# A change to a kernel

A Trainium2 kernel in raw Bass. Each change is traced through the code before it is run; then its result is given, and at the end why.

## The inputs

From the reference program:

~~~python
D_MODEL = 1024
BATCH = 1
SEQ = 512
DEPTH = 1
DEC_BATCH = 8
DEC_SEQ = 1
PAST_LEN = 4096
PAGE_SIZE = 128
MIX = D_MODEL
RET_WIDTH = MIX // 2
RET_HEADS = 4
RET_DK = RET_WIDTH // RET_HEADS
RET_DV = RET_WIDTH // RET_HEADS
RET_CHUNK = 128
CONV_WIDTH = MIX - RET_WIDTH
CONV_K = 3
IN_COLS = 4 * RET_WIDTH + 3 * CONV_WIDTH
ROPE_BASE = 10000.0
PEER_HEADS = 8
PEER_NKEYS = 128
PEER_NEXPERTS = PEER_NKEYS * PEER_NKEYS
PEER_DKEY = 256
PEER_HALF = PEER_DKEY // 2
PEER_TOPK = 16
PEER_BLOCK = 128
N_MOD = 6
EPS = 1e-6
kernel_name = "hybrid_retention_shortconv_peer_step"
_drawn_inputs = setup_inputs
def setup_inputs(seed: int = 0) -> dict:
    key = jax.random.key(seed)
    ks = jax.random.split(key, 24)
    f32 = jnp.float32
    nrm = lambda k, shape, s: jax.random.normal(k, shape, f32) * s
    D = D_MODEL
    return {
        "x_prompt": nrm(ks[0], (BATCH, SEQ, D), 1.0),
        "x_sample": nrm(ks[1], (DEC_BATCH, DEC_SEQ, D), 1.0),
        "c_prompt": nrm(ks[2], (BATCH, D), 1.0),
        "c_sample": nrm(ks[3], (DEC_BATCH, D), 1.0),
        "state_ret": nrm(ks[4], (DEPTH, DEC_BATCH, RET_HEADS, RET_DK, RET_DV), 0.5),
        "cache_conv": nrm(ks[5], (DEPTH, DEC_BATCH, CONV_K - 1, CONV_WIDTH), 1.0),
        "w_ada": nrm(ks[6], (DEPTH, D, N_MOD * D), 0.5 * D ** -0.5),
        "b_ada": nrm(ks[7], (DEPTH, N_MOD * D), 0.01),
        "g_pre1": 1.0 + nrm(ks[8], (DEPTH, D), 0.05),
        "g_post1": 1.0 + nrm(ks[9], (DEPTH, D), 0.05),
        "g_pre2": 1.0 + nrm(ks[10], (DEPTH, D), 0.05),
        "g_post2": 1.0 + nrm(ks[11], (DEPTH, D), 0.05),
        "w_in": nrm(ks[12], (DEPTH, D, IN_COLS), D ** -0.5),
        "w_out": nrm(ks[13], (DEPTH, MIX, D), MIX ** -0.5),
        "conv_w": nrm(ks[14], (DEPTH, CONV_K, CONV_WIDTH), CONV_K ** -0.5),
        "conv_b": nrm(ks[15], (DEPTH, CONV_WIDTH), 0.01),
        "w_q": nrm(ks[16], (DEPTH, D, PEER_HEADS * PEER_DKEY), D ** -0.5),
        "sub_keys": nrm(ks[17], (DEPTH, PEER_HEADS, 2, PEER_NKEYS, PEER_HALF), PEER_HALF ** -0.5),
        "u_tab": nrm(ks[18], (DEPTH, PEER_NEXPERTS, D), D ** -0.5),
        "v_tab": nrm(ks[19], (DEPTH, PEER_NEXPERTS, D), PEER_HEADS ** -0.5),
    }
def setup_inputs(seed=0):
    import zlib
    import numpy as np
    out = dict(_drawn_inputs(seed))
    spreads = {}
    factors = {'g_post2': 3.875, 'conv_b': 3.468}
    for name, (base, spread) in spreads.items():
        noise = np.random.default_rng([zlib.crc32(name.encode()), seed]).standard_normal(out[name].shape)
        drawn = base * np.exp(spread * noise) if base else spread * noise
        out[name] = __import__('jax').numpy.asarray(drawn.astype(out[name].dtype))
    for name, factor in factors.items():
        out[name] = (out[name] * factor).astype(out[name].dtype)
    return out
~~~

## The kernel

This version passes the check below. Parts that the changes do not touch are left out, as marked.

~~~python
from contextlib import ExitStack
import numpy as np
import concourse.bass as bass
from concourse import mybir
F32 = mybir.dt.float32
F32R = mybir.dt.float32r
U32 = mybir.dt.uint32
ALU = mybir.AluOpType
ACT = mybir.ActivationFunctionType
AX = mybir.AxisListType
P = 128
D = 1024
KD = D // P
SEQ = 512
NS = 8
T = SEQ + NS
TH = T // 2
# ... lines 18 to 21 left out
EPS = 1e-6
# ... lines 23 to 25 left out
PH = 8
NK = 128
TOPK = 16
HK = PH * TOPK
TT = 112
TILES = -(-T // TT)
ND = (TILES - 1) * TT
TG = T - ND
# ... lines 34 to 52 left out
def build(nc, xT, cT, w_ada, b_ada, gains, w_in, w_out, w_q, keysT, utab, vtab, s0, conv_s, conv_w,
# ... lines 54 to 56 left out
    with outer:
        def sb(stack, name, shape, dt=F32, side="left"):
            return stack.enter_context(nc.sbuf_tensor(name, shape, dt, side=side))
        def sem(name):
            return outer.enter_context(nc.semaphore(name))
# ... lines 62 to 66 left out
        co = sb(outer, "co", [P, 4, KD, 1 + NS])
        tsm = sb(outer, "tsm", [P, KD, NS])
        rs = sb(outer, "rs", [P, T])
        ones, ident, iota = cst[:, 0, :], cst[:, 1, :], cst[:, 2, :]
        ps = outer.enter_context(nc.psum_tensor("ps", [P, 8, 512], F32))
        def pair(n):
            return ps[:, 2 * n:2 * n + 2, 0:TH]
        def halves(ap):
            return ap.rearrange("p (a b) -> p a b", a=2)
        def residual(note, await_step, m, slot, x_ok):
            rs_of_samples = rs[:, SEQ:T].unsqueeze(1).to_broadcast([P, KD, NS])
            await_step(note(nc.vector.tensor_tensor(tsm[:], m[:, :, SEQ:T], rs_of_samples, ALU.mult)))
            await_step(note(nc.vector.tensor_tensor(tsm[:], tsm[:], co[:, slot, :, 1:1 + NS], ALU.mult)))
            nc.vector.tensor_tensor(x[:, :, SEQ:T], x[:, :, SEQ:T], tsm[:], ALU.add)
            scaled = []
            for k in range(KD + 1):
                if k < KD:
                    scaled.append(note(nc.vector.tensor_tensor(m[:, k, 0:SEQ], m[:, k, 0:SEQ], rs[:, 0:SEQ],
                                                               ALU.mult)))
                if k:
                    await_step(scaled[k - 1])
                    nc.vector.scalar_tensor_tensor(
                        x[:, k - 1, 0:SEQ], m[:, k - 1, 0:SEQ], co[:, slot, k - 1, 0:1], x[:, k - 1, 0:SEQ],
                        ALU.mult, ALU.add).then_inc(x_ok, 1)
# ... lines 91 to 94 left out
        io = dict(xT=xT, cT=cT, b_ada=b_ada, gains=gains, keysT=keysT, utab=utab, vtab=vtab, s0=s0,
# ... lines 96 to 99 left out
        mixer_stage(nc, sem, sb, pair, halves, residual, on_chip, hh, hl, qp, io,
                    {ADA: w_ada, WIN: w_in, WOUT: w_out, WQ: w_q})
        io["ahead"] = ahead_dram
        peer_stage(nc, sem, sb, pair, halves, residual, on_chip, hh, hl, packed, qp, io)
def mixer_stage(nc, sem, sb, pair, halves, residual, on_chip, hh, hl, qp, io, w_dram):
    x, h, mod, cst, gain, co, tsm, rs, ps = on_chip
    ones, ident = cst[:, 0, :], cst[:, 1, :]
    stack = ExitStack()
    with stack:
# ... lines 109 to 128 left out
        both = sb(stack, "both", [2 * (1 + NS), 1 + NS])
# ... lines 130 to 229 left out
        with nc.Block() as block:
            @block.sync
            def _(sp):
                sp.dma_start(cs[:], io["cT"]).then_inc(in_c, 16)
                def load(n):
                    kind, at = order[n]
                    if n >= NSLOT:
                        last = n - NSLOT
                        if last in split:
                            sp.wait_ge(wl_ok, split.index(last) + 1)
                        else:
                            sp.wait_ge(mod_mm, rows_at[last] + 1)
                    sp.dma_start(wr[:, n % NSLOT], w_dram[kind][at]).then_inc(w_slot[n % NSLOT], 16)
                load(0)
                sp.dma_start(x[:], io["xT"]).then_inc(in_x, 16)
                sp.dma_start(cst[:], io["consts"]).then_inc(in_cst, 16)
                for n in range(1, NSLOT):
                    load(n)
                for dst, name in ((bad[:], "b_ada"), (gain[:], "gains"), (cw[:], "conv_w"),
                                  (exs[:, :, 0:CK - 1, :], "conv_s"), (kde[:], "kdecay")):
                    sp.dma_start(dst, io[name]).then_inc(in_misc, 16)
                for n in range(NSLOT, len(order)):
                    load(n)
                    c = n - OUT_AT
                    if c == 0:
                        sp.wait_ge(blank_ok, 1)
                    if 0 <= c < CLEARS:
# ... lines 257 to 259 left out
                        sp.dma_start(io["gates"][g:g + size, :, i * wide:(i + 1) * wide]
                                     .rearrange("g p c a t -> p g (c a t)"),
                                     blank[:].unsqueeze(1).to_broadcast([P, size, TT * GB // 2])).then_inc(io["cleared"], 16)
                    if n == ROWS_1 + 2:
                        sp.dma_start(tg[:], io["trig"]).then_inc(in_trig, 16)
                    if n == ROWS_1 + 6:
                        for hd in range(2):
                            sp.dma_start(dec[:, hd, :], io["decay"][hd]).then_inc(in_dec[hd], 16)
                        sp.dma_start(state, io["s0"]).then_inc(in_state, 16)
                    if n == ROWS_1 + 14:
                        sp.wait_ge(rot_mul, 2 * RH)
                        sp.dma_start(sel, io["starts"]).then_inc(in_sel, 16)
            @block.tensor
            def _(pe):
                done = [0]
# ... lines 275 to 467 left out
            def _(act):
# ... lines 469 to 478 left out
                def high(i):
# ... lines 480 to 483 left out
                    nc.scalar.activation(wh[:, i % 2], wr[:, n % NSLOT], ACT.Copy).then_inc(wh_ok, 1)
                def root(n):
                    act.wait_ge(ms_ok, n)
                    nc.scalar.activation(rs[:], rs[:], ACT.Sqrt).then_inc(rt_ok, 1)
                def high_h(n, shift):
                    base = (n - 1) * (1 + KD)
                    act.wait_ge(hk_ok, base + 1)
                    nc.scalar.activation(hh[:, :, SEQ:T], tsm[:], ACT.Copy).then_inc(hh_ok, 1)
# ... lines 492 to 498 left out
                nc.scalar.activation(cp[:, :, 0:1 + NS], cs[:], ACT.Copy).then_inc(chi_ok, 1)
                high(0)
                act.wait_ge(in_x, 16)
                nc.scalar.activation(mix[:], x[:], ACT.Square).then_inc(sq_ok, 1)
# ... lines 503 to 510 left out
                for i in range(N_IN):
                    if i + 1 < N_IN:
                        high(IN_AT + i + 1)
                    if i == V_AT + 1:
                        act.wait_ge(v_mm, 2)
                        nc.scalar.activation(vt[:], ps[:, 0:CHUNKS, :], ACT.Copy).then_inc(v_ok, 1)
                        nc.scalar.activation(vs[:], ps[:, CHUNKS, :], ACT.Copy).then_inc(v_ok, 1)
# ... lines 518 to 531 left out
                nc.scalar.activation(hh[:, RH:KD], mix[:, RH:KD], ACT.Copy).then_inc(hc_ok, 1)
                high(HEADS_AT + 1)
                act.wait_ge(in_misc, 16 * 5)
                for hd in range(RH):
# ... lines 536 to 538 left out
                    for c in range(CHUNKS):
                        nc.scalar.activation(kd[:, c, :], ps[:, 4, c * P:(c + 1) * P], ACT.Copy,
                                             scale=kde[:, hd, c:c + 1]).then_inc(kd_ok, 1)
# ... lines 542 to 545 left out
                    nc.scalar.activation(qk[:, 1, hd, 0:SEQ], ps[:, 5, :], ACT.Copy).then_inc(o_ok, 1)
                    act.wait_ge(st_mm, hd + 1)
                    nc.scalar.activation(so[:, hd, :], ps[:, 6, 0:P], ACT.Copy).then_inc(st_ok, 1)
# ... lines 549 to 553 left out
                nc.scalar.activation(qk[:, 1, :, SEQ:T], ps[:, 2, 0:RH * NS].rearrange("p (h b) -> p h b", h=RH),
                                     ACT.Copy).then_inc(o_ok, 1)
                def high_rows(hd):
                    act.wait_ge(ret_ok, hd + 1)
                    nc.scalar.activation(hh[:, hd], mix[:, hd], ACT.Copy).then_inc(hh_ok, 1)
                for hd in range(RH):
# ... lines 560 to 564 left out
                    nc.scalar.activation(t1, qk[:, 1, hd, :], ACT.Square).then_inc(oq_ok, 1)
                    act.wait_ge(ve_ok, hd + 1)
                    nc.scalar.activation(t2, t2, ACT.Sqrt).then_inc(sd_ok, 1)
# ... lines 568 to 573 left out
                for b in range(KD):
# ... lines 575 to 578 left out
                    nc.scalar.activation(halves(mix[:, b, :]), pair((M0 + b) % RING), ACT.Square).then_inc(m_ok, 1)
                root(2)
                copy_rows(2)
                for k in range(KD):
                    act.wait_ge(x1_ok, k + 1)
                    nc.scalar.activation(mix[:, k], x[:, k], ACT.Square).then_inc(sq_ok, 1)
# ... lines 585 to 590 left out
                for b in range(2 * PH):
# ... lines 592 to 594 left out
                    nc.scalar.activation(halves(qp[:, b, :]), pair((Q2 + b) % RING), ACT.Copy).then_inc(qp_ok, 1)
                act.wait_ge(qp_ok, 2 * PH)
            @block.gpsimd
            def _(pool):
                nc.gpsimd.memset(ext[:, :, 0:CK - 1], 0.0).then_inc(zero_ok, 1)
                nc.gpsimd.memset(blank[:], 0.0).then_inc(blank_ok, 1)
                for n in range(2 * RH):
                    pool.wait_ge(rot_mul, n + 1)
                    nc.gpsimd.tensor_tensor(qk[:, n // RH, n % RH, :], mix[:, n % 2, :], mix[:, 2 + n % 2, :],
                                            ALU.add).then_inc(rot_ok, 1)
# ... lines 605 to 610 left out
                pool.dma_start(io["conv_p"], ext[:, :, SEQ:SEQ + CK - 1]).then_inc(stored, 16)
                pool.dma_start(io["conv_so"], exs[:, :, 1:CK, :]).then_inc(stored, 16)
# ... lines 613 to 615 left out
                for hd in range(2, RH):
                    pool.wait_ge(pr_ok, CHUNKS * (hd - 1))
                    pool.dma_start(dec[:, hd % 2, :], io["decay"][hd]).then_inc(in_dec[hd], 16)
                pool.wait_ge(st_ok, RH)
                pool.dma_start(io["ret_p"], so[:]).then_inc(stored, 16)
                pool.wait_ge(sn_ok, NS)
                pool.dma_start(io["ret_s"], state).then_inc(stored, 16)
                pool.wait_ge(stored, 16 * 4)
            @block.vector
            def _(dve):
                done = [0]
# ... lines 627 to 630 left out
                def await_step(n):
                    dve.wait_ge(steps, n)
                def link(ins):
                    await_step(note(ins))
# ... lines 635 to 660 left out
                def modulated(n, slot, shift, first_high):
# ... lines 662 to 664 left out
                    nc.vector.tensor_tensor(tsm[:], tsm[:], mod[:, shift * KD:(shift + 1) * KD, 1:1 + NS],
                                            ALU.add).then_inc(hk_ok, 1)
                    for k in range(KD + 2):
                        if k < KD:
                            nc.vector.scalar_tensor_tensor(h[:, k, 0:SEQ], x[:, k, 0:SEQ], co[:, slot, k, 0:1],
                                                           rs[:, 0:SEQ], ALU.mult, ALU.mult).then_inc(hk_ok, 1)
# ... lines 671 to 674 left out
                        if k >= 2:
                            dve.wait_ge(hh_ok, first_high + k)
                            nc.vector.scalar_tensor_tensor(
                                hl[:, k - 2, 0:SEQ], h[:, k - 2, 0:SEQ], mod[:, shift * KD + k - 2, 0:1],
                                hh[:, k - 2, 0:SEQ].bitcast(F32), ALU.add, ALU.subtract).then_inc(hl_ok, 1)
# ... lines 680 to 683 left out
                nc.vector.tensor_tensor(both[:], ident[0:2 * (1 + NS), 0:1 + NS],
                                        ident[0:2 * (1 + NS), 1 + NS:2 * (1 + NS)], ALU.add).then_inc(both_ok, 1)
# ... lines 686 to 696 left out
                for i in range(N_IN):
# ... lines 698 to 713 left out
                    if V_AT + 6 <= i < V_AT + 8:
                        dve.wait_ge(zero_ok, 1)
                        for b in range(WB * (i - V_AT - 6), WB * (i - V_AT - 5)):
# ... lines 717 to 723 left out
                            nc.vector.tensor_tensor(exs[:, b, CK - 1, :], xv[:, 1, SEQ - TH:TH],
                                                    c[:, SEQ:T], ALU.mult).then_inc(u_ok, 1)
                    if i >= V_AT + 8:
                        dve.wait_ge(u_ok, RH)
                        for j in range(CK):
                            for b in range(WB * (i - V_AT - 8), WB * (i - V_AT - 7)):
                                y = mix[:, RH + b, :]
                                for tap, out in ((ext[:, b, j:j + SEQ], y[:, 0:SEQ]), (exs[:, b, j, :], y[:, SEQ:T])):
# ... lines 732 to 734 left out
                                    else:
                                        last = nc.vector.scalar_tensor_tensor(out, tap, cw[:, b, j:j + 1], out,
                                                                              ALU.mult, ALU.add)
                            link(last)
                        for b in range(WB * (i - V_AT - 8), WB * (i - V_AT - 7)):
                            y = halves(mix[:, RH + b, :])
                            dve.wait_ge(proj_mm, B0 + b + 1)
                            nc.vector.tensor_tensor(y, pair((B0 + b) % RING), y, ALU.mult).then_inc(conv_ok, 1)
                low(HEADS_AT)
                for hd in range(RH):
# ... lines 745 to 747 left out
                    for c in range(CHUNKS):
                        dve.wait_ge(sc_mm, CHUNKS * hd + c + 1)
                        nc.vector.tensor_tensor(pr[:, c, 0:SEQ - c * P], ps[:, c, 0:SEQ - c * P],
                                                dec[:, hd % 2, 0:SEQ - c * P], ALU.mult).then_inc(pr_ok, 1)
# ... lines 752 to 754 left out
                for b in range(NS):
                    dve.wait_ge(vb_mm, b + 1)
                    for hd in range(RH):
                        last = nc.vector.scalar_tensor_tensor(
                            state[:, b, hd, :], ps[:, b % 2, hd * P:(hd + 1) * P],
                            qk[:, 1, hd, SEQ + b:SEQ + b + 1], state[:, b, hd, :], ALU.mult, ALU.add)
# ... lines 761 to 765 left out
                for hd in range(RH):
                    o = qk[:, 1, hd, :]
                    dve.wait_ge(mu_mm, hd + 1)
                    nc.vector.scalar_tensor_tensor(halves(o), pair(0), -1.0 / P, halves(o), ALU.mult, ALU.add)\
# ... lines 770 to 773 left out
                    nc.vector.tensor_scalar(halves(t2), pair(1), 1.0 / P, EPS, ALU.mult, ALU.add)\
                        .then_inc(ve_ok, 1)
                    dve.wait_ge(sd_ok, hd + 1)
                    link(nc.vector.reciprocal(t2, t2))
# ... lines 778 to 784 left out
                for i in range(1, D // WC):
                    low(OUT_AT + i)
                inverse_rms(2)
                residual(note, await_step, scr, 1, x1_ok)
# ... lines 789 to 795 left out
def peer_stage(nc, sem, sb, pair, halves, residual, on_chip, hh, hl, packed, qp, io):
    x, h, mod, cst, gain, co, tsm, rs, ps = on_chip
    ones, ident, iota = cst[:, 0, :], cst[:, 1, :], cst[:, 2, :]
# ... lines 799 to 805 left out
    PARTS = GB
# ... lines 807 to 825 left out
        last = -(-(c + 1) * CH // OH)
        return next(m for m in range(NK) if batches(m) >= last) + 6
    def summed(n):
        return 0 if n < G0 else min(HK, -(-(n - G0 + 1) * HK // (NK - G0 - 1)))
    stack, early = ExitStack(), ExitStack()
    with stack:
# ... lines 832 to 834 left out
        a = sb(stack, "a", [P, NA, T])
# ... lines 836 to 838 left out
        gate = sb(stack, "gate", [TT, TILES, HK])
        where = sb(stack, "where", [TT, TILES, HK], U32)
        row = sb(stack, "row", [TT, HK], U32)
        token = sb(stack, "token", [P, 2])
        on_q = qp[:].rearrange("p j t -> p (j t)")
        vg = on_q[0:TG, 0:NG * D].rearrange("p (n d) -> p n d", n=NG)
        packed.close()
        pairs = sb(stack, "pairs", [P, NP, 2, D], F32, "right")
# ... lines 847 to 863 left out
        posf = sb(early, "posf", [TT, HK])
        start = sb(early, "start", [TT, HK])
        over = sb(early, "over", [TT, HK])
        ex = sb(early, "ex", [TT, PH, TOPK])
        den = sb(early, "den", [TT, PH])
        pick = sb(early, "pick", [TT, 2, HK])
        spread = sb(early, "spread", [TT, SPREAD, 2, HK])
        flat = over
        quarter = start[:].bitcast(U32)
        pt = sb(early, "pt", [P, SPREAD, 3, TT])
        ga, eq = (on_q[:, n * NE * OH * P:(n + 1) * NE * OH * P].rearrange("p (e t n) -> p e t n", e=NE, t=OH)
                  for n in range(2))
        stage = sb(early, "stage", [P, 2, NK, CH])
        early.close()
        aa = sb(stack, "aa", [P, NV, GB, ND])
        gt = sb(stack, "gt", [P, NV, NCH, GB, CH])
        ch = sb(stack, "ch", [P, NL, ND], F32R)
# ... lines 881 to 888 stand in the diff
        uh_ok = sem("uh_ok")
        ul_ok = sem("ul_ok")
        w_mm = sem("w_mm")
        a_ok = sem("a_ok")
        a_kept = [sem(f"a_kept{n}") for n in range(NA)]
        s_mm = sem("s_mm")
        s_ok = sem("s_ok")
# ... lines 896 to 905 left out
        g_ok = sem("gate_ok")
        kept = [sem(f"kept{c}") for c in range(2)]
        aa_in = [sem(f"aa_in{n}") for n in range(NV)]
        g_in = [sem(f"g_in{n}") for n in range(NV)]
        c_ok = sem("c_ok")
        ch_ok = sem("ch_ok")
        cl_ok = sem("cl_ok")
# ... lines 913 to 924 stand in the diff
        products = io["ahead"].rearrange("n p t -> (n p t)")
        rows_of_a = products.rearrange("(g p t) -> g p t", p=P, t=GB * T)
        with nc.Block() as block:
            @block.sync
            def _(sp):
                def load(m):
                    if m >= NW:
                        sp.wait_ge(ul_ok, m - NW + 1)
                    src = io["utab"][m].rearrange("p k e -> p (k e)") if m < NK else io["vtab"][:, m - NK, :]
                    sp.dma_start(us[:, m % NW], src).then_inc(w_in[m % NW], 16)
                def load_pair(j):
                    if j < FIRST_PAIR + NP:
                        sp.wait_ge(w_mm, NK)
                    else:
                        sp.wait_ge(ul_ok, NK + 2 * (j - NP + 1))
                    for part in range(PARTS):
                        n, at = divmod(part, PARTS // 2)
                        columns = slice(at * 2 * D // PARTS, (at + 1) * 2 * D // PARTS)
                        sp.dma_start(pairs[:, j % NP, n, columns], io["vtab"][:, 2 * j + n, columns])\
                            .then_inc(v_in[j % NP], 16)
                def keep(m):
                    to, at = rows_of_a[m // GB], m % GB
                    sp.wait_ge(a_ok, m + 1)
                    for low, high, base in ((0, ND, 0), (ND, T, GB * ND)):
                        width = high - low
                        sp.dma_start(to[:, base + at * width:base + (at + 1) * width], a[:, m % NA, low:high])\
                            .then_inc(a_kept[m % NA], 16)
                def store(c):
                    sp.wait_ge(g_ok, -(-(c + 1) * CH // OH))
                    sp.dma_start(io["gates"][:, :, SCATTERED * TT // CH + c].rearrange("g p a t -> p g (a t)"),
                                 stage[:, c % 2].rearrange("p (g a) t -> p g (a t)", a=GB)).then_inc(kept[c % 2], 16)
                def coefficients(q):
                    if q == 0:
                        for i in range(SCATTERED):
                            sp.wait_ge(scattered[i], 16 * HK)
                        for c in range(2):
                            sp.wait_ge(kept[c], 16 * (SPREAD * TT // CH // 2))
                    if q >= NV:
                        sp.wait_ge(cl_ok, (q - NV + 1) * GB)
                    for n in range(GB * q, GB * (q + 1)):
                        sp.wait_ge(*stored(n))
                    for at in range(PARTS):
                        sp.dma_start(aa[:, q % NV, at], rows_of_a[q][:, at * ND:(at + 1) * ND])\
                            .then_inc(aa_in[q % NV], 16)
                    for at in range(PARTS):
                        some = slice(at * NCH // PARTS, (at + 1) * NCH // PARTS)
                        sp.dma_start(gt[:, q % NV, some], io["gates"][q, :, some]).then_inc(g_in[q % NV], 16)
                load(0)
                sp.dma_start(keys[:], io["keysT"]).then_inc(in_keys, 16)
# ... lines 974 to 983 left out
                for m in range(NK + 2 * FIRST_PAIR - 6, NK):
                    keep(m)
                for j in range(FIRST_PAIR, FIRST_PAIR + NP):
                    load_pair(j)
                for n in range(NK):
                    q, j = (n + 2) // GB + NV - 1, n // 2 + NP
                    if n % GB == GB - 2 and NV <= q < NGRP:
# ... lines 991 to 1000 stand in the diff
                    tile = slice(i * TT, min(T, (i + 1) * TT))
                    rows = tile.stop - tile.start
                    for m in range(first, past):
                        if i or m >= 2:
                            pe.wait_ge(s_ok, i * 4 + m - 1)
                        for j in range(4 * m, 4 * m + 4):
                            last = nc.tensor.matmul(ps[0:rows, m % 2, (j % 4) * NK:(j % 4 + 1) * NK], qp[:, j, tile],
                                                    keys[:, j, :], start=True, stop=True)
                        last.then_inc(s_mm, 1)
                def turn():
                    pe.wait_ge(pick_ok, TILES - 1)
                    pe.wait_ge(s_ok, 4 * TILES)
                    for i in range(SPREAD):
                        for j in range(3):
                            src = gate[:, SCATTERED + i, :] if j == 2 else spread[:, i, j, :]
                            last = nc.tensor.transpose(ps[:, i, j * TT:(j + 1) * TT], src, ident[0:TT, 0:TT])
                        last.then_inc(pt_mm, 1)
                def matrices(b):
# ... lines 1019 to 1023 left out
                    for t in range(OH):
                        last = nc.tensor.matmul(ps[:, b % 2, t * P:(t + 1) * P], ga[:, b % NE, t, :],
# ... lines 1026 to 1029 left out
                for m in range(NK):
# ... lines 1031 to 1033 left out
                    out = pair(1 + m % 3)
                    for k in range(KD):
                        hi, lo = (w[:, m % NH, k * P:(k + 1) * P] for w in (uh, ul))
                        for q, (w, r) in enumerate(((hi, hl), (hi, hh), (lo, hh))):
                            for half in range(2):
                                last = nc.tensor.matmul(out[:, half, :], w, r[:, k, half * TH:(half + 1) * TH],
# ... lines 1040 to 1053 left out
                for n in range(NK):
                    m = NK + n
                    pe.wait_ge(ul_ok, m + 1)
                    pe.wait_ge(cl_ok, n + 1)
                    for k in range(KD):
                        hi, lo = (w[:, m % NH, k * P:(k + 1) * P] for w in (uh, ul))
                        for q, (w, r) in enumerate(((hi, cl), (hi, ch), (lo, ch))):
                            last = nc.tensor.matmul(ps[:, k, 0:ND], w, r[:, n % NL, :],
                                                    start=(n == 0 and q == 0), stop=(n == NK - 1 and q == 2))
                        if n == NK - 1:
# ... lines 1064 to 1084 stand in the diff
                    act.wait_ge(*landed(m))
                    if m >= NH:
                        act.wait_ge(w_mm, m - NH + 1)
                    nc.scalar.activation(uh[:, m % NH], raw(m), ACT.Copy).then_inc(uh_ok, 1)
                def gelu(m):
                    act.wait_ge(w_mm, m + 1)
                    if m >= NA:
                        act.wait_ge(*stored(m - NA))
                    nc.scalar.activation(halves(a[:, m % NA]), pair(1 + m % 3), ACT.Gelu_apprx_tanh).then_inc(a_ok, 1)
                def scores(i, first, past):
                    if i and first == 0:
                        act.wait_ge(pick_ok, i)
                    for m in range(first, past):
                        act.wait_ge(s_mm, i * 4 + m + 1)
                        rows = min(TT, T - i * TT)
                        nc.scalar.activation(s[0:rows, 4 * m:4 * m + 4, :], ps[0:rows, m % 2, :]
                                             .rearrange("p (j n) -> p j n", n=NK), ACT.Copy).then_inc(s_ok, 1)
# ... lines 1102 to 1104 left out
                def copied(b):
                    act.wait_ge(g_mm, b + 1)
                    at, gates = b * OH, ps[:, b % 2, :].rearrange("p (t n) -> p t n", t=OH)
                    while at < (b + 1) * OH:
# ... lines 1109 to 1112 left out
                        last = nc.scalar.activation(
                            stage[:, c % 2, :, at - c * CH:upto - c * CH].rearrange("p n t -> p t n"),
                            gates[:, at - b * OH:upto - b * OH, :], ACT.Copy)
                        at = upto
                    last.then_inc(g_ok, 1)
                def high_coefficients(n):
# ... lines 1119 to 1121 left out
                    nc.scalar.activation(ch[:, n % NL], aa[:, n // GB % NV, n % GB], ACT.Copy).then_inc(ch_ok, 1)
# ... lines 1123 to 1125 left out
                for m in range(LAST):
# ... lines 1127 to 1132 left out
                    if m == B0 - 1:
                        for i in range(SPREAD):
                            act.wait_ge(pt_mm, i + 1)
                            nc.scalar.activation(pt[:, i], ps[:, i, 0:3 * TT].rearrange("p (j t) -> p j t", j=3),
                                                 ACT.Copy).then_inc(pt_ok, 1)
                    for i in range(TILES):
                        if i and m == score_block(i):
                            scores(i, 0, 2)
                        if i and m == score_block(i) + 1:
                            scores(i, 2, 4)
                        if m == exp_block(i):
# ... lines 1144 to 1161 stand in the diff
                words = products.unsqueeze(1)
                values = io["vtab"].rearrange("a b d -> (a b) d")
                pool.wait_ge(io["cleared"], 16 * CLEARS)
                for i, hd in [(0, hd) for hd in range(4)] + [(1 - n % 2, n // 2 + 4 * (n % 2)) for n in range(PH)]\
                        + [(1, hd) for hd in range(4, PH)]:
                    pool.wait_ge(pick_ok, i + 1)
                    if hd:
                        pool.wait_ge(scattered[i], 16 * TOPK * hd)
                    for r in range(hd * TOPK, (hd + 1) * TOPK):
                        nc.gpsimd.indirect_dma_start(
                            out=gates, out_offset=bass.IndirectOffsetOnAxis(ap=where[:, i, r:r + 1], axis=0),
                            in_=gate[:, i, r:r + 1], in_offset=None, compute_op=ALU.add).then_inc(scattered[i], 16)
# ... lines 1174 to 1177 left out
                for r in range(-GCH, HK):
                    if r + GCH < HK:
                        at = r + GCH
                        nc.gpsimd.indirect_dma_start(
                            out=ag[:, at:at + 1], out_offset=None, in_=words,
                            in_offset=bass.IndirectOffsetOnAxis(ap=where[0:TG, TILES - 1, at:at + 1], axis=0))\
                            .then_inc(ag_in[at // GCH], 16)
                    if r >= 0:
                        if r >= NG:
                            pool.wait_ge(fg_ok, r - NG + 1)
                        nc.gpsimd.indirect_dma_start(
# ... lines 1189 to 1194 stand in the diff
                lows = [0]
                calls = [0]
                sums = [0]
                def step(ins):
                    done[0] += 1
                    ins.then_inc(steps, 1)
                    return done[0]
                def await_step(n):
                    dve.wait_ge(steps, n)
                def settle():
                    dve.wait_ge(steps, done[0])
# ... lines 1206 to 1230 left out
                def choose(i):
                    sets = range(2 * PH)
                    calls[0] = 0
                    for j in sets:
# ... lines 1235 to 1238 left out
                        if j == 2 * PH - 1:
                            step(last)
                        between()
                    settle()
                    for j in sets:
                        last = nc.vector.match_replace(s2[:, j, :], top[:, j, 0:8], s[:, j, :], LOWEST)
                        if j == 2 * PH - 1:
                            step(last)
# ... lines 1247 to 1251 left out
                    for j in sets:
                        last = nc.vector.max(top[:, j, 8:16], s2[:, j, :])
                        if j == 2 * PH - 1:
                            step(last)
# ... lines 1256 to 1259 left out
                    while r < TOPK:
                        n = ROW.count(ROW[r])
                        w = ROW[r]
                        last = nc.vector.tensor_tensor(
                            cand[:, :, AT[r]:AT[r] + n * w].rearrange("p h (a b) -> p h a b", b=w),
                            both[:, 0, :, r:r + n].unsqueeze(3).to_broadcast([TT, PH, n, w]),
                            both[:, 1, :, 0:w].unsqueeze(2).to_broadcast([TT, PH, n, w]), ALU.add)
                        r += n
                    step(last)
# ... lines 1269 to 1271 left out
                    step(last)
# ... lines 1273 to 1276 left out
                    step(last)
                    step(nc.vector.tensor_copy(topf[:], topi[:]))
# ... lines 1279 to 1282 left out
                    step(last)
# ... lines 1284 to 1290 left out
                    step(last)
# ... lines 1292 to 1299 left out
                    step(last)
                    nc.vector.tensor_tensor(ex[:], best[:], best[:, :, 0:1].to_broadcast([TT, PH, TOPK]),
                                            ALU.subtract).then_inc(best_ok, 1)
                    settle()
                    step(nc.vector.tensor_copy(posf[:], pos[:].rearrange("p h k -> p (h k)")))
# ... lines 1305 to 1309 left out
                    nc.vector.tensor_scalar(over[:], posf[:], -float(AT[8]), 0.0, ALU.add, ALU.max)
                    step(nc.vector.tensor_tensor(work, posf[:].unsqueeze(2).to_broadcast([TT, HK, TOPK]),
                                                 starts.unsqueeze(1).to_broadcast([TT, HK, TOPK]), ALU.is_ge))
                    settle()
                    wide = work2[:, :, 0:8]
                    step(nc.vector.tensor_tensor(wide, work[:, :, 1:9],
                                                 widths.unsqueeze(1).to_broadcast([TT, HK, 8]), ALU.mult))
                    settle()
                    step(nc.vector.tensor_tensor(by_head(work), by_head(work),
                                                 diff[:].unsqueeze(2).to_broadcast(shape), ALU.mult))
                    step(nc.vector.tensor_reduce(start[:], wide, AX.X, ALU.add))
                    between(8)
                    await_step(done[0] - 1)
                    step(nc.vector.tensor_reduce(pick[:, 0, :], work, AX.X, ALU.add))
                    await_step(done[0] - 1)
                    step(nc.vector.tensor_tensor(start[:], start[:], over[:], ALU.add))
                    settle()
                    step(nc.vector.tensor_tensor(posf[:], posf[:], start[:], ALU.subtract))
                    settle()
                    step(nc.vector.tensor_tensor(work, posf[:].unsqueeze(2).to_broadcast([TT, HK, TOPK]),
                                                 iota[0:TT, 0:TOPK].unsqueeze(1).to_broadcast([TT, HK, TOPK]),
                                                 ALU.is_equal))
                    dve.wait_ge(ex_ok, i + 1)
                    step(nc.vector.tensor_reduce(den[:], ex[:], AX.X, ALU.add))
                    settle()
                    step(nc.vector.tensor_tensor(by_head(work), by_head(work),
                                                 keys_at[:, 1].unsqueeze(2).to_broadcast(shape), ALU.mult))
                    step(nc.vector.reciprocal(den[:], den[:]))
                    between(8)
                    settle()
                    nc.vector.tensor_tensor(gate[:, i, :].rearrange("p (h k) -> p h k", h=PH), ex[:],
                                            den[:].unsqueeze(2).to_broadcast([TT, PH, TOPK]), ALU.mult)
                    step(nc.vector.tensor_reduce(pick[:, 1, :], work, AX.X, ALU.add))
# ... lines 1343 to 1346 left out
                    step(nc.vector.tensor_scalar(quarter, pick[:, 1, :], 1.0 / GB, 0.625, ALU.mult, ALU.add))
                    if i == TILES - 1:
                        step(nc.vector.scalar_tensor_tensor(row[:], pick[:, 0, :], float(NK), pick[:, 1, :],
                                                            ALU.mult, ALU.add))
                    settle()
                    step(nc.vector.scalar_tensor_tensor(flat[:], quarter, float(P), pick[:, 0, :],
                                                        ALU.mult, ALU.add))
                    step(nc.vector.scalar_tensor_tensor(pick[:, 1, :], quarter, -float(GB), pick[:, 1, :],
                                                        ALU.mult, ALU.add))
                    settle()
                    wide, tall, base = (T, TG, GB * ND) if i == TILES - 1 else (ND, CH, i * TT * GB)
                    step(nc.vector.tensor_scalar(flat[:], flat[:], float(GB * wide),
                                                float(base + GB * tall - P * GB * wide), ALU.mult, ALU.add))
                    settle()
                    step(nc.vector.scalar_tensor_tensor(flat[:], pick[:, 1, :], float(tall), flat[:],
                                                        ALU.mult, ALU.add))
                    settle()
                    at = token[0:TT, 0:1] if i == TILES - 1 else token[0:TT, 1:2]
                    nc.vector.tensor_scalar(where[:, i, :], flat[:], at, None, ALU.add).then_inc(pick_ok, 1)
# ... lines 1366 to 1375 left out
                def gathered():
                    r = sums[0]
                    sums[0] += 1
                    if r % GCH == 0:
                        part = slice(r, r + GCH)
                        dve.wait_ge(ag_in[r // GCH], 16 * GCH)
                        step(nc.vector.tensor_tensor(ag[:, part], ag[:, part], gate[0:TG, TILES - 1, part], ALU.mult))
                        await_step(done[0])
                    dve.wait_ge(vg_in[r % NG], 16 * (r // NG + 1))
                    if r:
                        dve.wait_ge(fg_ok, r)
                    nc.vector.scalar_tensor_tensor(fg[:], vg[:, r % NG, :], ag[:, r:r + 1], fg[:],
                                                   ALU.mult, ALU.add).then_inc(fg_ok, 1)
                step(nc.vector.tensor_tensor(rs[:, 0:P], ident, iota, ALU.mult))
                await_step(done[0])
                step(nc.vector.tensor_reduce(token[:, 0:1], rs[:, 0:P], AX.X, ALU.add))
                await_step(done[0])
                step(nc.vector.tensor_scalar(token[:, 1:2], token[:, 0:1], float(CH), None, ALU.is_ge))
                for c in range(2, TT // CH):
                    await_step(done[0])
                    step(nc.vector.scalar_tensor_tensor(token[:, 1:2], token[:, 0:1], float(c * CH), token[:, 1:2],
                                                        ALU.is_ge, ALU.add))
                await_step(done[0])
                step(nc.vector.scalar_tensor_tensor(token[:, 1:2], token[:, 1:2], float((GB - 1) * CH), token[:, 0:1],
                                                    ALU.mult, ALU.add))
# ... lines 1401 to 1406 left out
                for m in range(lows[0], LAST):
                    n = m - NK
                    if n == -LEAD:
                        dve.wait_ge(kept[0], 16 * (SPREAD * TT // CH // 2))
                        dve.wait_ge(kept[1], 16 * (SPREAD * TT // CH // 2))
                        nc.vector.memset(fg[:], 0.0)
                    if 0 <= n + LEAD < NK:
                        coefficients(n + LEAD)
                    low()
                    if 0 <= n + 1 < NK:
# ... lines 1417 to 1434 stand in the diff
    f32 = np.float32
    a = {k: np.asarray(v) for k, v in inputs.items()}
    laid = {}
    def rows_to_partitions(m):
        return np.ascontiguousarray(m.reshape(-1, P, m.shape[-1]).transpose(1, 0, 2))
    def columns(w):
        return np.ascontiguousarray(w.reshape(KD, P, -1, WC).transpose(2, 1, 0, 3))
    tokens = np.concatenate([a["x_prompt"][0], a["x_sample"][:, 0]])
    laid["xT"] = rows_to_partitions(tokens.T)
    laid["cT"] = rows_to_partitions(np.concatenate([a["c_prompt"], a["c_sample"]]).T)
    laid["w_ada"] = columns(a["w_ada"][0])
    laid["b_ada"] = np.ascontiguousarray(a["b_ada"][0].reshape(-1, P).T)
    laid["gains"] = np.ascontiguousarray(
        np.stack([a[n][0].reshape(KD, P) for n in ("g_pre1", "g_post1", "g_pre2", "g_post2")]).transpose(2, 0, 1))
    laid["w_in"] = columns(a["w_in"][0])
    laid["w_out"] = columns(a["w_out"][0])
    laid["w_q"] = columns(a["w_q"][0])
    laid["keysT"] = np.ascontiguousarray(a["sub_keys"][0].reshape(2 * PH, NK, P).transpose(2, 0, 1))
    laid["utab"] = np.ascontiguousarray(a["u_tab"][0].reshape(NK, NK, KD, P).transpose(1, 3, 2, 0))
    laid["vtab"] = np.ascontiguousarray(a["v_tab"][0].reshape(NK, NK, D))
# ... lines 1455 to 1458 left out
    half = P // 2
    freqs = (f32(10000.0) ** (-np.arange(half, dtype=f32) / half)).astype(f32)
    where = np.concatenate([np.arange(SEQ), np.full(NS, PAST)]).astype(f32)
# ... lines 1462 to 1467 left out
    rel = np.arange(SEQ)[None, :] - np.arange(P)[:, None]
    laid["decay"] = np.where(rel >= 0, gamma[:, None, None] ** np.maximum(rel, 0), 0.0).astype(f32)
    age = SEQ - 1 - np.arange(SEQ).reshape(CHUNKS, P)
# ... lines 1471 to 1475 left out
    laid["consts"] = np.ascontiguousarray(np.stack(
        [np.ones((P, P)), np.eye(P), np.tile(np.arange(P), (P, 1)), rows]).transpose(1, 0, 2).astype(f32))
# ... lines 1478 to 1480 left out
    outs = {"yT": (P, KD, T), "ret_p": (P, RH, P), "conv_p": (P, RH, CK - 1), "ret_s": (P, NS, RH, P),
# ... lines 1482 to 1484 left out
    args["ahead_dram"] = nc.dram_tensor("ahead_dram", (AHEAD, P, T), F32, kind="Internal").ap()
    build(nc, **args)
    r = run_bass_kernel_spmd(nc, [laid], core_ids=[0]).results[0]
    y = r["yT"].transpose(2, 1, 0).reshape(T, D)
    return (y[None, :SEQ], y[SEQ:, None, :],
# ... lines 1490 to 1493 left out
~~~

## The check

Each version is built for the chip and then run in the instruction-level simulator with its race detector on. The run must end, and the outputs must be finite and agree with the reference within bounds. A version can fail by a data race, a semaphore race, a deadlock, NaN or inf, wrong values, a read of memory that it has not written, or a refusal by the build. The simulator fills memory that was never written with NaN and refuses most reads of bytes that still belong to an earlier tile. The race detector takes semaphore waits and drains, with what follows from them, as order. Queue order serves between TensorE's matmuls and transposes, except in the row-tile case below; on another engine it does not order a compute instruction's write after an earlier compute instruction's read, whatever the distance. It also counts as data races, when nothing orders them, two engines on one PSUM bank and 32-partition quadrant, reads included; two matmuls from different row tiles of one tiling mode into one bank and quadrant; and two Pool instructions in which different Q7 cores both read or both write the same 16 partitions, the cores being counted from each operand's start partition. A wait on an engine's compute instruction covers its earlier compute instructions. Most reads of SBUF or PSUM bytes last written under another tensor's name are refused, padding included.

## Change 1, to the kernel above

~~~diff
--- before.py
+++ after.py
@@ -881,8 +881,13 @@
         cl = sb(stack, "cl", [P, NL, ND], F32R)
         fg = sb(stack, "fg", [TG, D])
         ag = sb(stack, "ag", [TG, HK])
+        gr = sb(stack, "gr", [TG, 1])
+        dr = sb(stack, "dr", [TT, ND // TT])
         acc = h
         squares = qp[:, 0:KD, :]
+        gathered_squares = on_q[0:TG, KD * T:KD * T + D]
+        TP = SEQ - ND
+        ON_POOL = (0, 2, 4)
         in_keys = sem("in_keys")
         w_in = [sem(f"w_in{n}") for n in range(NW)]
         v_in = [sem(f"v_in{n}") for n in range(NP)]
@@ -913,12 +918,21 @@
         ag_in = [sem(f"ag_in{n}") for n in range(HK // GCH)]
         vg_in = [sem(f"vg_in{n}") for n in range(NG)]
         fg_ok = sem("fg_ok")
+        gms_ok = sem("gms_ok")
+        grt_ok = sem("grt_ok")
+        fn_ok = sem("fn_ok")
         f_mm = sem("f_mm")
         f_ok = sem("f_ok")
+        fs_ok = sem("fs_ok")
+        fm_ok = sem("fm_ok")
         fsq_ok = sem("fsq_ok")
+        sum_ok = sem("sum_ok")
         ft_mm = sem("ft_mm")
-        fss_mm, fms_ok, frt_ok = (sem(n) for n in ("fss_mm", "fms_ok", "frt_ok"))
+        fss_mm, fms_ok, frt_ok, fr_ok = (sem(n) for n in ("fss_mm", "fms_ok", "frt_ok", "fr_ok"))
+        fb_mm = sem("fb_mm")
+        t_ok = sem("t_ok")
         y_ok = sem("y_ok")
+        yp_ok = sem("yp_ok")
         y_out = sem("y_out")
         def stored(n):
             return a_kept[n % NA], 32 * (n // NA + 1)
@@ -991,10 +1005,13 @@
                         coefficients(q)
                     if n % 2 and FIRST_PAIR + NP <= j < NK // 2:
                         load_pair(j)
-                for k in range(0, KD, 2):
-                    sp.wait_ge(y_ok, k + 2)
-                    sp.dma_start(io["yT"][:, k:k + 2], x[:, k:k + 2]).then_inc(y_out, 16)
-                sp.wait_ge(y_out, 16 * KD // 2)
+                for k in range(KD):
+                    if k in ON_POOL:
+                        sp.wait_ge(yp_ok, ON_POOL.index(k) + 1)
+                    else:
+                        sp.wait_ge(y_ok, k + 1 - len([n for n in ON_POOL if n < k]))
+                    sp.dma_start(io["yT"][:, k], x[:, k]).then_inc(y_out, 16)
+                sp.wait_ge(y_out, 16 * KD)
             @block.tensor
             def _(pe):
                 def scores(i, first, past):
@@ -1064,21 +1081,26 @@
                             last.then_inc(f_mm, 1)
                     if n < NK - 1:
                         last.then_inc(w_mm, 1)
-                pe.wait_ge(fg_ok, HK)
+                pe.wait_ge(fn_ok, 1)
+                pe.wait_ge(f_ok, 2)
+                pe.wait_ge(fsq_ok, 2)
                 for k in range(KD):
-                    pe.wait_ge(f_ok, k // 4 + 1)
-                    pe.wait_ge(fsq_ok, k // 4 + 1)
-                    last = nc.tensor.transpose(ps[:, k // 4, k % 4 * TG:(k % 4 + 1) * TG], fg[:, k * P:(k + 1) * P],
-                                               ident[0:TG, 0:TG])
-                    if k % 4 == 3:
-                        last.then_inc(ft_mm, 1)
-                pe.wait_ge(f_ok, 4)
-                pe.wait_ge(fsq_ok, KD + 2)
-                for k in range(KD):
-                    for half in range(2):
-                        last = nc.tensor.matmul(pair(1)[:, half, :], ones, squares[:, k, half * TH:(half + 1) * TH],
-                                                start=(k == 0), stop=(k == KD - 1))
+                    columns = fg[:, k * P:(k + 1) * P]
+                    nc.tensor.transpose(ps[:, 0, k * TP:(k + 1) * TP], columns[0:TP], ident[0:TP, 0:TP])
+                    last = nc.tensor.transpose(ps[:, 1, ND + k * NS:ND + (k + 1) * NS], columns[TP:TG],
+                                               ident[TP:TG, TP:TG])
+                last.then_inc(ft_mm, 1)
+                pe.wait_ge(sum_ok, 1)
+                pe.wait_ge(fs_ok, 1)
+                for c in range(ND // TT):
+                    last = nc.tensor.matmul(ps[0:TT, 1, c:c + 1], squares[:, 0, c * TT:(c + 1) * TT], ones[:, 0:1],
+                                            start=True, stop=True)
                 last.then_inc(fss_mm, 1)
+                pe.wait_ge(fr_ok, 1)
+                for c in range(ND // TT):
+                    last = nc.tensor.matmul(ps[:, 1, c * TT:(c + 1) * TT], dr[:, c:c + 1].to_broadcast([TT, P]),
+                                            ident[0:TT, 0:TT], start=True, stop=True)
+                last.then_inc(fb_mm, 1)
             @block.scalar
             def _(act):
                 def high(m):
@@ -1144,18 +1166,17 @@
                             exponential(i)
                     if 0 <= m + LEAD - NK + 1 < NK:
                         high_coefficients(m + LEAD - NK + 1)
-                act.wait_ge(fg_ok, HK)
+                act.wait_ge(gms_ok, 1)
+                nc.scalar.activation(gr[:], gr[:], ACT.Sqrt).then_inc(grt_ok, 1)
                 for k in range(KD):
                     act.wait_ge(f_mm, k + 1)
                     nc.scalar.activation(squares[:, k, 0:ND], ps[:, k, 0:ND], ACT.Square).then_inc(fsq_ok, 1)
-                for q in range(2):
-                    act.wait_ge(ft_mm, q + 1)
-                    nc.scalar.activation(squares[:, 4 * q:4 * q + 4, ND:T],
-                                         ps[:, q, 0:4 * TG].rearrange("p (k t) -> p k t", k=4), ACT.Square)\
-                        .then_inc(fsq_ok, 1)
-                act.wait_ge(fms_ok, 1)
-                nc.scalar.activation(rs[:], rs[:], ACT.Sqrt).then_inc(frt_ok, 1)
-                act.wait_ge(frt_ok, 1)
+                for k in range(2, KD):
+                    if k == KD - 2:
+                        act.wait_ge(fms_ok, 1)
+                        nc.scalar.activation(dr[:], dr[:], ACT.Sqrt).then_inc(frt_ok, 1)
+                    nc.scalar.activation(acc[:, k, 0:ND], ps[:, k, 0:ND], ACT.Copy, scale=co[:, 3, k, 0:1])                        .then_inc(fm_ok, 1)
+                act.wait_ge(fm_ok, KD - 2)
             @block.gpsimd
             def _(pool):
                 gates = io["gates"].rearrange("g p c a t -> (g p c a t)").unsqueeze(1)
@@ -1189,6 +1210,10 @@
                             out=vg[:, r % NG, :], out_offset=None, in_=values,
                             in_offset=bass.IndirectOffsetOnAxis(ap=row[0:TG, r:r + 1], axis=0))\
                             .then_inc(vg_in[r % NG], 16)
+                for n, k in enumerate(ON_POOL):
+                    pool.wait_ge(t_ok, k + 1)
+                    nc.gpsimd.tensor_tensor(x[:, k, 0:ND], x[:, k, 0:ND], acc[:, k, 0:ND], ALU.add).then_inc(yp_ok, 1)
+                pool.wait_ge(yp_ok, len(ON_POOL))
             @block.vector
             def _(dve):
                 done = [0]
@@ -1417,18 +1442,58 @@
                         low_coefficients(n + 1)
                     while n >= 0 and sums[0] < summed(n):
                         gathered()
+                dve.wait_ge(fg_ok, HK)
+                step(nc.vector.tensor_tensor(gathered_squares, fg[:], fg[:], ALU.mult))
+                await_step(done[0])
+                step(nc.vector.tensor_reduce(gr[:], gathered_squares, AX.X, ALU.add))
+                await_step(done[0])
+                nc.vector.tensor_scalar(gr[:], gr[:], 1.0 / D, EPS, ALU.mult, ALU.add).then_inc(gms_ok, 1)
+                dve.wait_ge(grt_ok, 1)
+                step(nc.vector.reciprocal(gr[:], gr[:]))
+                await_step(done[0])
+                nc.vector.tensor_scalar(fg[:], fg[:], gr[:], None, ALU.mult).then_inc(fn_ok, 1)
+                for k in range(2):
+                    dve.wait_ge(fsq_ok, k + 1)
+                    nc.vector.tensor_scalar(acc[:, k, 0:ND], ps[:, k, 0:ND], co[:, 3, k, 0:1], None, ALU.mult)                        .then_inc(f_ok, 1)
+                for k in range(1, KD):
+                    dve.wait_ge(fsq_ok, k + 1)
+                    last = nc.vector.tensor_tensor(squares[:, 0, 0:ND], squares[:, 0, 0:ND], squares[:, k, 0:ND],
+                                                   ALU.add)
+                    if k < KD - 1:
+                        await_step(step(last))
+                last.then_inc(sum_ok, 1)
+                dve.wait_ge(ft_mm, 1)
+                nc.vector.tensor_tensor(tsm[:], ps[:, 1, ND:SEQ].rearrange("p (k t) -> p k t", k=KD),
+                                        co[:, 3, :, 1:1 + NS], ALU.mult).then_inc(fs_ok, 1)
+                step(nc.vector.tensor_tensor(
+                    acc[:, :, ND:SEQ], ps[:, 0, :].rearrange("p (k t) -> p k t", k=KD),
+                    co[:, 3, :, 0:1].to_broadcast([P, KD, TP]), ALU.mult))
+                dve.wait_ge(fss_mm, 1)
+                nc.vector.tensor_scalar(dr[:], ps[0:TT, 1, 0:ND // TT], 1.0 / D, EPS, ALU.mult, ALU.add)\
+                    .then_inc(fms_ok, 1)
+                await_step(done[0])
+                nc.vector.tensor_tensor(x[:, :, ND:SEQ], x[:, :, ND:SEQ], acc[:, :, ND:SEQ], ALU.add)
+                dve.wait_ge(frt_ok, 1)
+                nc.vector.reciprocal(dr[:], dr[:]).then_inc(fr_ok, 1)
+                dve.wait_ge(fs_ok, 1)
+                nc.vector.tensor_tensor(x[:, :, SEQ:T], x[:, :, SEQ:T], tsm[:], ALU.add)
+                dve.wait_ge(fb_mm, 1)
+                def scaled(k):
+                    if k < 2:
+                        dve.wait_ge(f_ok, k + 1)
+                    else:
+                        dve.wait_ge(fm_ok, k - 1)
+                    nc.vector.tensor_tensor(acc[:, k, 0:ND], acc[:, k, 0:ND], ps[:, 1, 0:ND], ALU.mult).then_inc(t_ok, 1)
+                def added(k):
+                    if k in ON_POOL:
+                        return
+                    dve.wait_ge(t_ok, k + 1)
+                    nc.vector.tensor_tensor(x[:, k, 0:ND], x[:, k, 0:ND], acc[:, k, 0:ND], ALU.add).then_inc(y_ok, 1)
                 for k in range(KD):
-                    dve.wait_ge(fsq_ok, k + 1)
-                    nc.vector.tensor_copy(acc[:, k, 0:ND], ps[:, k, 0:ND]).then_inc(f_ok, 1)
-                for q in range(2):
-                    dve.wait_ge(fsq_ok, KD + q + 1)
-                    nc.vector.tensor_copy(acc[:, 4 * q:4 * q + 4, ND:T],
-                                          ps[:, q, 0:4 * TG].rearrange("p (k t) -> p k t", k=4)).then_inc(f_ok, 1)
-                dve.wait_ge(fss_mm, 1)
-                nc.vector.tensor_scalar(halves(rs[:]), pair(1), 1.0 / D, EPS, ALU.mult, ALU.add).then_inc(fms_ok, 1)
-                dve.wait_ge(frt_ok, 1)
-                await_step(step(nc.vector.reciprocal(rs[:], rs[:])))
-                residual(step, await_step, acc, 3, y_ok)
+                    scaled(k)
+                    if k:
+                        added(k - 1)
+                added(KD - 1)
 def kernel(**inputs):
     from concourse import bacc
     from concourse.bass_utils import run_bass_kernel_spmd
~~~

### Trace

1. Hunks in order.
- New tiles `gr` [TG,1], `dr` [TT, ND//TT]; view `gathered_squares` in `qp`; `TP`, `ON_POOL`.
- New semaphores `gms_ok`, `grt_ok`, `fn_ok`, `fs_ok`, `fm_ok`, `sum_ok`, `fr_ok`, `fb_mm`, `t_ok`, `yp_ok`.
- SP: eight stores of `x[:, k]`, waiting on `y_ok` or `yp_ok`.
- PE: transposes of `fg` into banks 0 and 1, sum matmuls and broadcast matmuls into bank 1.
- ACT: Sqrt of `gr` and `dr`, squares of banks 0..7, scaled copies of banks 2..7.
- Pool: adds into `x` for k = 0, 2, 4.
- DVE: norm of `fg`, sum of squares, new residual in place of `residual(...)`.

2. Constants. T = 520, TT = 112, TILES = 5, ND = 448, TG = 72, TP = 64, ND//TT = 4. Bank 0 takes 8·64 = 512 columns; bank 1 takes columns 448 + 8k, ending at 512. Both fit. `gathered_squares` covers columns 4160..5184 of `on_q`, just past `squares` (8·520 = 4160) and within 16·520 = 8320.

3. `gathered_squares` overlaps `vg`. Its write follows `dve.wait_ge(fg_ok, HK)`, so all 128 `gathered()` reads are complete, and each of those waited on `vg_in`. It is written before the reduce reads it, under the name `qp`. The chain reduce, `tensor_scalar`, Sqrt, reciprocal, scale is linked by `await_step`, `gms_ok` and `grt_ok`. The removed `act.wait_ge(fg_ok, HK)` guarded `squares` against `vg`; `gms_ok` is raised after that same count, so ACT stays covered.

4. Are banks 0 and 1 free when the transposes start? ACT squares banks 0, 1 (`fsq_ok` 1, 2), DVE reads them after `fsq_ok` and raises `f_ok` to 2, PE waits for `f_ok` ≥ 2 and `fsq_ok` ≥ 2. ACT's copies run `for k in range(2, KD)`, so they stay off banks 0 and 1, and DVE no longer reads banks 2..7. No cross-engine overlap here.

5. The transposes themselves. `columns[0:TP]` with `ident[0:64, 0:64]` starts at partition 0 and is row tile (0, 64 rows). `columns[TP:TG]` with `ident[64:72, 64:72]` starts at partition 64, a legal tile position (0/32/64/96), and both operands start there. These are different row tiles, and they write different banks: 0 and 1. All eight writes into bank 1 come from the same row tile. Against the earlier accumulation matmuls in banks 0 and 1, order comes by `f_mm` → `fsq_ok` → PE's wait. With the split over two banks, the two row tiles' transposes share no bank here.

6. The sum matmuls write `ps[0:TT, 1, c:c+1]` from a full 128-row operand, after transposes from the row tile at 64 wrote bank 1. Is there an order beyond the queue? `pe.wait_ge(fs_ok, 1)`: the `tsm` instruction follows `dve.wait_ge(ft_mm, 1)`, and `ft_mm` sits on the last transpose. It also ends DVE's read of bank 1 before PE writes. The next DVE instruction reads bank 0 only. Four `start=True` matmuls in one bank each overwrite their own column and nothing accumulates; the Trainium skill, "PSUM — Partial Sum Buffer", states that the first flag clears bits and leaves data, so columns 0..3 survive.

7. The broadcast matmuls write `ps[:, 1, 0:448]` after `fr_ok`. DVE's read of `ps[0:TT, 1, 0:4]` raised `fms_ok`, which leads through `frt_ok` to `fr_ok`; ordered. Values: out[p, c·112 + j] = dr[j, c], and dr[j, c] is the inverse rms of token c·112 + j from step 6. The stationary operand `dr[:, c:c+1].to_broadcast([TT, P])` has partition step one row and free step 0; dtype fp32 on both sides, output 112 columns. The Trainium skill does not say whether a zero free step is refused on TensorE. This stays a small open risk of refusal.

8. DVE sum of squares. Each add waits `fsq_ok` ≥ k+1 (k = 1 needs 2, covering row 0) and is chained by `await_step(step(last))`; the last raises `sum_ok` = 1, on which PE waits. `step` returns the count, so the chain holds for k = 1..6.

9. Writers of `acc`, `tsm`, `x` against earlier readers.
- `acc[:, :, ND:SEQ]` is written under `step`, and `await_step(done[0])` precedes the add into `x[:, :, ND:SEQ]`.
- `tsm` is read after `dve.wait_ge(fs_ok, 1)`.
- `acc = h` was already the target of the old copies, after `fsq_ok`; the new ACT writes follow `f_mm` waits, which come after PE's whole stream. The lines showing `h`'s other uses are left out.
- `scaled(k)`: k = 0, 1 wait `f_ok` 1, 2; k = 2 waits `fm_ok` 1; k = 7 waits `fm_ok` 6 = KD − 2. Counts agree.
- ACT's copies read the banks that ACT's squares read: same engine, reads only.

10. Are `x[:, k, ND:T]` updates complete before the stores? The two adds carry no increment. For k = 1, SP waits `y_ok` ≥ 2 − 1 = 1, raised by a later DVE instruction, which covers earlier ones. For k = 0, SP waits `yp_ok` ≥ 1; Pool waited `t_ok` ≥ 1 from `scaled(0)`, also later on DVE than both adds. `y_ok` targets: k = 3 → 4 − 2 = 2, k = 5 → 6 − 3 = 3, k = 6 → 4, k = 7 → 5; `added` fires for 1, 3, 5, 6, 7 in that order. `y_out` reaches 128 = 16·8.

11. Pool adds. Three consecutive `tensor_tensor` calls, all operands starting at partition 0, so each core keeps its own 16 partitions in both instructions; columns differ per k. Operands are SBUF only. `t_ok` ≥ 1, 3, 5 covers `scaled(0)`, `(2)`, `(4)`. DVE's concurrent `added` touches other rows k.

12. Deadlock? ACT blocks at `gms_ok` after its loop; DVE raises it after `fg_ok` = 128, and `summed(127)` = min(128, …) completes the gathers within the loop. ACT blocks at `fms_ok` at k = 6; DVE raises it after `fss_mm`, which needs `sum_ok` and `fs_ok`, neither depending on `fm_ok`. PE's transposes need `fn_ok`, `f_ok`, all earlier on DVE than `ft_mm`'s wait. Each new semaphore has one incrementing engine. No cycle appears.

13. Values. Tokens 448..519: `fg` normalised per partition over D, transposed, times `co[:, 3]` column 0 (prompt, 64 tokens) or columns 1..8 (samples), added to `x`. Layout `(k t)` matches `k*TP` and `ND + k*NS`. Tokens 0..447: psum·co·inverse rms. Same formula as the old residual. Each DVE instruction has at most one PSUM tensor input. Space growth is 20 bytes of data per partition; the total cannot be formed.

14. Weighing. No certain fault was found. The riskiest new access is the repeated reuse of bank 1 across row tiles and engines, closed by `pe.wait_ge(fs_ok, 1)` and `pe.wait_ge(fr_ok, 1)`. Remaining possibilities: refusal of the zero-step stationary operand or of the 8-row transpose, then a race through left-out lines. The forecast is a pass.

Verdict before the run: it passes the check (chance of passing: 72 in 100).

### Result

The version passed the check.

## Why change 1 passed

A near version failed with a data race:

~~~text
PsumBankConflict: PSUM bank conflict (core 0): Activation READ(ps) and the earlier DVE READ(ps) both use PSUM bank 0, partitions 0-31, and nothing orders them: the earlier instruction is DVE instruction #2112 and engine Activation is only synchronized with DVE instructions through #2109.
Prior Instruction I-22515 : DVE TensorCopy wait:S[f_mm]>=1 out=[dt.float32@h_set:[[4160, 128], [1, 448]]] in=[dt.float32@ps_set:[[4096, 128], [1, 448]]]  update:S[f_ok]++1
Current Instruction I-17716 : ACT Activation wait:S[f_mm]>=1 out=[dt.float32@qp_set:[[8320, 128], [1, 448]]] in=[dt.float32@ps_set:[[4096, 128], [1, 448]], 0, 1, 0] func=ActivationFunctionType.Square  update:S[fsq_ok]++1
~~~

From that version to this one (the hunks that bear on the fault; 6 others are left out):

~~~diff
--- before.py
+++ after.py
@@ -1451,6 +1454,6 @@
                 nc.vector.tensor_scalar(fg[:], fg[:], gr[:], None, ALU.mult).then_inc(fn_ok, 1)
                 for k in range(2):
-                    dve.wait_ge(f_mm, k + 1)
-                    nc.vector.tensor_copy(acc[:, k, 0:ND], ps[:, k, 0:ND]).then_inc(f_ok, 1)
+                    dve.wait_ge(fsq_ok, k + 1)
+                    nc.vector.tensor_scalar(acc[:, k, 0:ND], ps[:, k, 0:ND], co[:, 3, k, 0:1], None, ALU.mult)                        .then_inc(f_ok, 1)
                 for k in range(1, KD):
                     dve.wait_ge(fsq_ok, k + 1)
~~~

The change holds at the hand-over of PSUM banks 0 and 1 from ACT to DVE. ACT reads `ps[:, k, 0:ND]` for `ACT.Square` after `f_mm` and raises `fsq_ok`. DVE reads the same bank for k = 0, 1 only after `dve.wait_ge(fsq_ok, k + 1)`. ACT's scaled copies run over `range(2, KD)`, banks that DVE no longer reads. The kernel before the change had the same wait ahead of its copies.

The near version had `dve.wait_ge(f_mm, k + 1)` in that place. Both engines were released by `f_mm` ≥ 1, as the message prints for I-22515 (DVE copy of 448 columns, raising `f_ok`) and I-17716 (ACT Square, raising `fsq_ok`). ACT was ordered only through DVE #2109, likely the `tensor_scalar` that raises `gms_ok`; the reciprocal and the scaling of `fg` follow, then the copy at #2112.

The rule, from the message and from the Trainium skill, "PSUM — Partial Sum Buffer": two engines may not access one bank and 32-partition quadrant unordered, even when both only read. That page reports an error status and wrong read data on trn2, so the wait is needed on a chip too. A chip run of this version: not run.

The trace in hindsight. Step 4 decided it: DVE reads banks 0 and 1 "after `fsq_ok`", the wait the near version lacked. Step 14 ranked bank 1 reuse as riskier than this.

Step 9 is false in "which come after PE's whole stream": `f_mm` reaches 8 when the accumulation loop ends; 16 transposes and 8 matmuls follow.

Step 3's overlap with `vg` needs NG ≥ 5, and NG is not printed. Step 9 (`h`'s other uses) and step 12 (`LAST`) also rested on left-out lines.

The pass settles that the build and simulator accept the zero-step `dr[:, c:c + 1].to_broadcast([TT, P])` and the 8-row transpose; on a chip, not run.

To carry over. When a change lets two engines read one matmul result out of PSUM, check that the second reader is ordered after the first reader's read of that bank and quadrant, by a wait on the first reader's semaphore or by another wait or drain from which that read's completion follows; a shared wait on the matmul's semaphore alone releases both at once.
